# A change to a kernel

A Trainium2 kernel in Tile. Each change is traced through the code before it is run; then its result is given, and at the end why.

## The inputs

From the reference program:

~~~python
D_MODEL = 1024
BATCH = 1
SEQ = 512
DEPTH = 2
CHUNK = 64
N_MIXERS = 2
N_SB_LAYERS = (DEPTH + 1) // 2
N_TM_LAYERS = DEPTH // 2
SB_HEADS = 16
SB_HEAD_DIM = D_MODEL // SB_HEADS
SB_QBLOCK = 128
TM_CHUNK = 128
TM_GROUPS = 8
TM_GROUP_DIM = D_MODEL // TM_GROUPS
D_FF = -(-8 * D_MODEL // (3 * 256)) * 256
EPS = 1e-6
kernel_name = "hybrid_stickbreak_tokenmlp_swiglu"
_drawn_inputs = setup_inputs
def setup_inputs(seed: int = 0) -> dict:
    key = jax.random.key(seed)
    ks = jax.random.split(key, 24)
    D = D_MODEL
    def nrm(k, shape, s):
        return jax.random.normal(k, shape, jnp.float32) * s
    return {
        "x": nrm(ks[0], (BATCH, SEQ, D), 1.0),
        "c": nrm(ks[1], (BATCH, D), 1.0),
        "mix_ada_w": nrm(ks[2], (DEPTH, D, 3 * D), 0.5 * D ** -0.5),
        "mix_ada_b": nrm(ks[3], (DEPTH, 3 * D), 0.02),
        "mix_pre_g": 1.0 + nrm(ks[4], (DEPTH, D), 0.02),
        "mix_post_g": 1.0 + nrm(ks[5], (DEPTH, D), 0.02),
        "sb_w_qkv": nrm(ks[6], (N_SB_LAYERS, D, 3 * D), D ** -0.5),
        "sb_w_o": nrm(ks[7], (N_SB_LAYERS, D, D), D ** -0.5),
        "tm_w_in": nrm(ks[8], (N_TM_LAYERS, D, 2 * D), D ** -0.5),
        "tm_ln_g": 1.0 + nrm(ks[9], (N_TM_LAYERS, D), 0.02),
        "tm_w_s": nrm(ks[10], (N_TM_LAYERS, TM_GROUPS, TM_CHUNK, TM_CHUNK), TM_CHUNK ** -0.5),
        "tm_b_s": 1.0 + nrm(ks[11], (N_TM_LAYERS, TM_GROUPS, TM_CHUNK), 0.02),
        "tm_w_out": nrm(ks[12], (N_TM_LAYERS, D, D), D ** -0.5),
        "ffn_ada_w": nrm(ks[13], (DEPTH, D, 3 * D), 0.5 * D ** -0.5),
        "ffn_ada_b": nrm(ks[14], (DEPTH, 3 * D), 0.02),
        "ffn_pre_g": 1.0 + nrm(ks[15], (DEPTH, D), 0.02),
        "ffn_post_g": 1.0 + nrm(ks[16], (DEPTH, D), 0.02),
        "ffn_w_gate": nrm(ks[17], (DEPTH, D, D_FF), D ** -0.5),
        "ffn_w_up": nrm(ks[18], (DEPTH, D, D_FF), D ** -0.5),
        "ffn_w_down": nrm(ks[19], (DEPTH, D_FF, D), D_FF ** -0.5),
    }
def setup_inputs(seed=0):
    import zlib
    import numpy as np
    out = dict(_drawn_inputs(seed))
    spreads = {}
    factors = {'mix_pre_g': 5.84,
     'mix_post_g': 6.536,
     'tm_ln_g': 59.49,
     'tm_b_s': 52.241,
     'ffn_pre_g': 5.039,
     'ffn_post_g': 22.288}
    for name, (base, spread) in spreads.items():
        noise = np.random.default_rng([zlib.crc32(name.encode()), seed]).standard_normal(out[name].shape)
        drawn = base * np.exp(spread * noise) if base else spread * noise
        out[name] = __import__('jax').numpy.asarray(drawn.astype(out[name].dtype))
    for name, factor in factors.items():
        out[name] = (out[name] * factor).astype(out[name].dtype)
    return out
~~~

## The kernel

This version passes the check below.

~~~python
from contextlib import ExitStack
import numpy as np
import concourse.bass as bass
import concourse.tile as tile
from concourse import mybir
from concourse._compat import with_exitstack
F32 = mybir.dt.float32
F32R = mybir.dt.float32r
AF = mybir.ActivationFunctionType
ALU = mybir.AluOpType
P = 128
T = 512
NT = T // P
D = 1024
KD = D // P
DFF = 2816
KF = DFF // P
NPAIR = 8
EPS = 1e-6
BIG = -float(2.0**100)
@with_exitstack
def trunk(ctx: ExitStack, tc: tile.TileContext, A: dict, out: bass.AP):
    nc = tc.nc
    consts = ctx.enter_context(tc.tile_pool(name="consts", bufs=1))
    wraw = ctx.enter_context(tc.tile_pool(name="wraw", bufs=3))
    wpool = ctx.enter_context(tc.tile_pool(name="wpool", bufs=5))
    adap = ctx.enter_context(tc.tile_pool(name="adap", bufs=1))
    adas = ctx.enter_context(tc.tile_pool(name="adas", bufs=1))
    npool = ctx.enter_context(tc.tile_pool(name="npool", bufs=2))
    small = ctx.enter_context(tc.tile_pool(name="small", bufs=4))
    s4 = ctx.enter_context(tc.tile_pool(name="s4", bufs=24))
    psum = ctx.enter_context(tc.tile_pool(name="psum", bufs=1, space=bass.MemoryType.PSUM))
    uid = [0]
    last_sqrt = [None]
    def nm(s):
        uid[0] += 1
        return f"{s}_{uid[0]}"
    def slot(dt, name, a=2, b=512):
        return s4.tile([P, a, b], dt, tag="s4", name=nm(name))
    def bank(name, tag="b"):
        return psum.tile([P, 512], F32, tag=tag, bufs=6 if tag == "b" else 2, name=nm(name))
    pe = {"prev": None, "chain": False}
    def pe_op(b):
        if pe["chain"] and pe["prev"] is not None:
            tc.add_manual_dep(
                b.ins, pe["prev"].ins.name,
                mybir.DependencyInfo(mybir.DependencyClass.NoSync, mybir.DependencyReason.DATA),
                reason="order",
            )
        pe["prev"] = b
    def mm(o, l, r, start, stop):
        pe_op(nc.tensor.matmul(o, l, r, start=start, stop=stop, skip_group_check=True))
    def transpose(o, i):
        pe_op(nc.tensor.transpose(o, i, ident))
    def mm3(o, lh, ll, rh, rl, start, stop):
        mm(o, lh, rh, start, False)
        mm(o, lh, rl, False, False)
        mm(o, ll, rh, False, stop)
    def load(dst, src):
        nc.sync.dma_start(out=dst, in_=src)
    def split(hi, lo, src, hi_dve=False):
        if hi_dve:
            nc.vector.tensor_copy(hi, src)
        else:
            nc.scalar.activation(hi, src, AF.Copy)
        nc.vector.tensor_tensor(lo, src, hi.bitcast(F32), ALU.subtract)
    stream = []
    got = []
    LOOK = 3
    turn = [-1]
    wpools = [(wpool, 5)]
    def wemit():
        n = len(got)
        src, a, b, _ = stream[n]
        turn[0] = (turn[0] + 1) % sum(c for _, c in wpools)
        pool = wpools[0][0] if turn[0] < wpools[0][1] else wpools[1][0]
        raw = wraw.tile([P, a, b], F32, tag="raw", name=nm("raw"))
        load(raw[:], src)
        h = pool.tile([P, a, b], F32R, tag="wh", name=nm("wh"))
        l = pool.tile([P, a, b], F32R, tag="wl", name=nm("wl"))
        split(h[:], l[:], raw[:])
        got.append((h, l))
    taken = [0]
    def wget(src):
        n = taken[0]
        taken[0] += 1
        while len(got) < min(n + 1 + LOOK, len(stream)):
            wemit()
        assert stream[n][3] == src, (stream[n][3], src)
        return got[n]
    def wadd(key, a, b, *idx):
        ap = A[key]
        stream.append((ap[idx], a, b, (key,) + idx))
    wadd("wv", 2, 512, 0, 0)
    wadd("wqk", 8, P, 0, 0)
    wadd("wqk", 8, P, 0, 1)
    for j in range(1, 4):
        wadd("wv", 2, 512, 0, j)
    for j in range(4):
        wadd("wv", 2, 512, 1, j)
    for i in range(1, NPAIR):
        wadd("wqk", 8, P, i, 0)
        wadd("wqk", 8, P, i, 1)
    for k in range(KD):
        wadd("wo", 1, D, k)
    for l in range(2):
        for f in range(KF):
            wadd("wgu", 8, P, l, f, 0)
            wadd("wgu", 8, P, l, f, 1)
        for f in range(KF):
            wadd("wdown", 1, D, l, f)
        if l == 0:
            for m in range(6):
                wadd("win_u", 8, P, m)
            for hf in range(2):
                for j in range(4):
                    wadd("win_v", 2, 512, hf, j)
            for m in range(6, KD):
                wadd("win_u", 8, P, m)
            for k in range(KD):
                wadd("wout", 1, D, k)
    cc = wraw.tile([P, 8, P], F32, tag="raw", name="cc")
    load(cc[:, 0:5, :], A["consts"])
    cT = consts.tile([P, KD], F32, name="cT")
    load(cT[:], A["c"])
    cols = consts.tile([P, 4, KD], F32, name="cols")
    load(cols[:], A["cols"])
    x0 = []
    for tt in range(NT):
        xt = slot(F32, "x0", 1, 1024)
        load(xt[:, 0, :], A["x"][tt * P : (tt + 1) * P, :])
        x0.append(xt[:, 0, :])
    identt = consts.tile([P, P], F32, name="identt")
    nc.vector.tensor_copy(identt[:], cc[:, 0, :])
    ident = identt[:]
    cr = consts.tile([P, 5, P], F32R, name="cr")
    nc.vector.tensor_copy(cr[:], cc[:, 0:5, :])
    ident_r, tri_r, mask_r, ones_r, mones_r = [cr[:, i, :] for i in range(5)]
    epsb = consts.tile([P, 1], F32, name="epsb")
    nc.vector.memset(epsb[:], EPS)
    oneb = consts.tile([P, 1], F32, name="oneb")
    nc.vector.memset(oneb[:], 1.0)
    sc = consts.tile([P, KD], F32, name="sc")
    nc.scalar.activation(sc[:], cT[:], AF.Silu)
    lng = cols[:, 3, :]
    def ada_acc_gen(box, src, n, nk, bias_row=None):
        acc = adas.tile([P, 512], F32, tag="acc", bufs=2, name=nm("acc"))
        box.append(acc)
        nc.gpsimd.memset(acc[:, :n], 0.0)
        if bias_row is not None:
            load(acc[0:1, :n], bias_row)
        for q in range(KD // nk):
            raw = wraw.tile([P, nk, n], F32, tag="raw", name=nm("rawada"))
            load(raw[:], src[q])
            for k in range(nk):
                kk = q * nk + k
                nc.vector.scalar_tensor_tensor(
                    acc[:, :n], raw[:, k, :], sc[:, kk : kk + 1], acc[:, :n], ALU.mult, ALU.add
                )
                yield
    def ada_acc(*a):
        box = []
        for _ in ada_acc_gen(box, *a):
            pass
        return box[0]
    def ada_block(s, part, b, dst):
        c = slice(b * 512, (b + 1) * 512)
        box = []
        yield from ada_acc_gen(
            box, A["ada"][s, part, b], 512, 2, A["adab"][s, part, b : b + 1, :]
        )
        acc = box[0]
        h = adas.tile([P, 512], F32R, tag="acch", name=nm("acch"))
        l = adas.tile([P, 512], F32R, tag="accl", name=nm("accl"))
        split(h[:], l[:], acc[:])
        yield
        yield
        ps = bank("adaps", "p")
        mm(ps[:], ones_r, h[:], True, False)
        mm(ps[:], ones_r, l[:], False, True)
        if part == 0:
            nc.scalar.activation(dst[:, c], ps[:], AF.Copy)
            return
        g = adas.tile([P, 512], F32, tag="gv", name=nm("gv"))
        row = A["pre_g"] if part == 1 else A["post_g"]
        load(g[:], row[s : s + 1, c].to_broadcast([P, 512]))
        if part == 1:
            nc.vector.scalar_tensor_tensor(dst[:, c], ps[:], 1.0, g[:], ALU.add, ALU.mult)
        else:
            nc.vector.tensor_tensor(dst[:, c], ps[:], g[:], ALU.mult)
    class Bg:
        def __init__(self, s):
            self.s = s
            self.G = adap.tile([P, D], F32, tag="G", name=nm("G"))
            if s < 3:
                self.A = adap.tile([P, D], F32, tag="A", name=nm("A"))
                self.B = adap.tile([P, D], F32, tag="B", name=nm("B"))
            self.gen = self.run()
        def run(self):
            s = self.s
            for b in range(2):
                if s < 3:
                    yield from ada_block(s + 1, 1, b, self.A)
                    yield from ada_block(s + 1, 0, b, self.B)
                yield from ada_block(s, 2, b, self.G)
        def step(self, n=1):
            for _ in range(n):
                if next(self.gen, self) is self:
                    return
    def rms(parts, name):
        ss = small.tile([P, 1], F32, tag="ss", name=nm("ss"))
        if len(parts) == 2:
            nc.vector.tensor_tensor(ss[:], parts[0], parts[1], ALU.add)
            src = ss[:]
        else:
            src = parts[0]
        sd = small.tile([P, 1], F32, tag="sd", name=nm("sd"))
        last_sqrt[0] = nc.scalar.activation(
            sd[:], src, AF.Sqrt, bias=epsb[:], scale=1.0 / D
        )
        r = small.tile([P, 1], F32, tag="r", name=nm("r"))
        nc.vector.reciprocal(r[:], sd[:])
        return r
    def new_hT():
        return [
            (slot(F32R, "hTh"), slot(F32R, "hTl")) for _ in range(KD // 2)
        ]
    def hTk(hT, k, lo, n):
        h, l = hT[k // 2]
        return h[:, k % 2, lo : lo + n], l[:, k % 2, lo : lo + n]
    def boundary(s, tt, y, bg, xin, hT):
        sq = small.tile([P, 2], F32, tag="sq", name=nm("sq"))
        t = npool.tile([P, D], F32, tag="n", name=nm("t"))
        for hf in range(2):
            nc.scalar.activation(
                t[:, hf * 512 : (hf + 1) * 512], y[hf][:], AF.Square,
                accum_out=sq[:, hf : hf + 1],
            )
        r2 = rms([sq[:, 0:1], sq[:, 1:2]], "r2")
        for hf in range(2):
            c = slice(hf * 512, (hf + 1) * 512)
            nc.vector.scalar_tensor_tensor(
                t[:, c], y[hf][:], r2[:, 0:1], bg.G[:, c], ALU.mult, ALU.mult
            )
        x = xin[tt]
        nc.vector.tensor_tensor(x[:], x[:], t[:], ALU.add)
        if s == 3:
            load(out[tt * P : (tt + 1) * P, :], x[:])
            return
        h = t
        sx = small.tile([P, 1], F32, tag="sx", name=nm("sx"))
        nc.scalar.activation(h[:], x[:], AF.Square, accum_out=sx[:])
        r1 = rms([sx[:]], "r1")
        nc.vector.scalar_tensor_tensor(h[:], x[:], r1[:, 0:1], bg.A[:], ALU.mult, ALU.mult)
        nc.vector.tensor_tensor(h[:], h[:], bg.B[:], ALU.add)
        for q in range(2):
            ps = bank("tp")
            for k in range(4):
                kk = q * 4 + k
                transpose(ps[:, k * P : (k + 1) * P], h[:, kk * P : (kk + 1) * P])
            for k2 in range(2):
                th, tl = hT[q * 2 + k2]
                src = ps[:, k2 * 256 : (k2 + 1) * 256].rearrange("p (a b) -> p a b", a=2)
                split(
                    th[:, :, tt * P : (tt + 1) * P], tl[:, :, tt * P : (tt + 1) * P], src
                )
    def out_proj(s, nk, get_act, wkey, J, bg, xin, hT, nxt=(), pre=None):
        y = [[None, None] for _ in range(NT)]
        def step(k, tt, a, w, halves=(0, 1)):
            for hf in halves:
                if k == 0:
                    y[tt][hf] = bank("y", "p" if tt == 3 else "b")
                mm3(
                    y[tt][hf][:],
                    a[0][:, tt * P : (tt + 1) * P], a[1][:, tt * P : (tt + 1) * P],
                    w[0][:, 0, hf * 512 : (hf + 1) * 512],
                    w[1][:, 0, hf * 512 : (hf + 1) * 512],
                    k == 0, k == nk - 1,
                )
        npre = 0
        if pre is not None:
            npre, y[3] = len(pre["w"]), pre["y"]
        for k in range(nk - J):
            a = get_act(k)
            w = pre["w"][k] if k < npre else wget(wkey(k))
            for tt in range(NT - (k < npre)):
                step(k, tt, a, w)
        tail = [(k, get_act(k), wget(wkey(k))) for k in range(nk - J, nk)]
        if hT is not None and not hT:
            hT.extend(new_hT())
        for tt in range(NT):
            for hf in range(2):
                for k, a, w in tail:
                    step(k, tt, a, w, (hf,))
            if tt < 2:
                boundary(s, tt, y[tt], bg, xin, hT)
        for n, tt in enumerate((2, 3)):
            if nxt:
                nxt[n]()
            boundary(s, tt, y[tt], bg, xin, hT)
        for f in nxt[2:]:
            f()
    bg = Bg(0)
    b1 = consts.tile([P, KD], F32, name="b1")
    nc.vector.tensor_scalar(b1[:], cols[:, 0, :], 1.0, None, ALU.add)
    xhT = [slot(F32, "xhT") for _ in range(4)]
    for tt in range(NT):
        xt = x0[tt]
        junk = npool.tile([P, D], F32, tag="n", name=nm("junk"))
        sx = small.tile([P, 1], F32, tag="sx", name=nm("sx"))
        nc.scalar.activation(junk[:], xt, AF.Square, accum_out=sx[:])
        r1 = rms([sx[:]], "r1")
        nc.vector.tensor_scalar(xt, xt, r1[:, 0:1], None, ALU.mult)
        for q in range(2):
            ps = bank("tp0")
            for k in range(4):
                kk = q * 4 + k
                transpose(ps[:, k * P : (k + 1) * P], xt[:, kk * P : (kk + 1) * P])
            for k2 in range(2):
                nc.scalar.activation(
                    xhT[q * 2 + k2][:, :, tt * P : (tt + 1) * P],
                    ps[:, k2 * 256 : (k2 + 1) * 256].rearrange("p (a b) -> p a b", a=2),
                    AF.Copy,
                )
    hT = new_hT()
    Vh = [[slot(F32R, "Vh") for _ in range(2)] for _ in range(2)]
    Vl = [[slot(F32R, "Vl") for _ in range(2)] for _ in range(2)]
    def v_step(vb, hf, k, w):
        for tt in range(NT):
            a, b = hTk(hT, k, tt * P, P)
            mm3(vb[tt][:], a, b, w[0][:, k % 2, :], w[1][:, k % 2, :], k == 0, k == KD - 1)
    def v_evac(vb, hf):
        for tt in range(NT):
            split(Vh[hf][tt // 2][:, tt % 2, :], Vl[hf][tt // 2][:, tt % 2, :], vb[tt][:])
    vb = [bank("v0") for _ in range(NT)]
    pq0, pk0 = bank("pq"), bank("pk")
    onec = oneb[:, 0:1]
    def cols0(acc, off, k):
        ps = bank("ab0", "p")
        mm(ps[:, 0:1], acc[:, off : off + P], onec, True, True)
        mm(ps[:, 1:2], acc[:, off + P : off + 256], onec, True, True)
        Ac = small.tile([P, 1], F32, tag="Ac", name=nm("Ac"))
        Bc = small.tile([P, 1], F32, tag="Bc", name=nm("Bc"))
        nc.vector.tensor_scalar(
            Ac[:], ps[:, 0:1], b1[:, k : k + 1], cols[:, 2, k : k + 1], ALU.add, ALU.mult
        )
        nc.vector.tensor_scalar(Bc[:], ps[:, 1:2], cols[:, 1, k : k + 1], None, ALU.add)
        xk = xhT[k // 2][:, k % 2, :]
        nc.scalar.activation(xk, xk, AF.Identity, scale=Ac[:], bias=Bc[:])
        h, l = hTk(hT, k, 0, T)
        split(h, l, xk)
        return h, l
    wqk0 = None
    for k in range(KD):
        if k < 2:
            acc, off = ada_acc(A["ada0s"][k], 256, 4), 0
        elif k % 2 == 0:
            acc, off = ada_acc(A["ada0p"][k // 2 - 1], 512, 2), 0
        else:
            off = 256
        h, l = cols0(acc, off, k)
        if k % 2 == 0:
            wv = wget(("wv", 0, k // 2))
        v_step(vb, 0, k, wv)
        if wqk0 is None:
            wqk0 = (wget(("wqk", 0, 0)), wget(("wqk", 0, 1)))
        for w, pb in zip(wqk0, (pq0, pk0)):
            mm3(pb[:], w[0][:, k, :], w[1][:, k, :], h, l, k == 0, k == KD - 1)
    v_evac(vb, 0)
    bg.step(20)
    vb = [bank("v1") for _ in range(NT)]
    for k in range(KD):
        if k % 2 == 0:
            wv = wget(("wv", 1, k // 2))
        v_step(vb, 1, k, wv)
    v_evac(vb, 1)
    o8 = []
    with tc.tile_pool(name="att", bufs=1) as att, tc.tile_pool(name="att2", bufs=2) as att2:
        qk = {}
        def evac_q(i, pq):
            q = slot(F32R, "q")
            nc.scalar.activation(q[:, 0, :], pq[:], AF.Copy, scale=0.125)
            nc.vector.scalar_tensor_tensor(
                q[:, 1, :], pq[:], 0.125, q[:, 0, :].bitcast(F32), ALU.mult, ALU.subtract
            )
            qk[i] = [q]
        def evac_k(i, pk):
            kt = slot(F32R, "k")
            split(kt[:, 0, :], kt[:, 1, :], pk[:])
            qk[i].append(kt)
        early = {"y": [None, None], "w": []}
        def filler():
            for i in range(1, NPAIR):
                for e, evac in enumerate((evac_q, evac_k)):
                    pb = bank("pqk", "p")
                    w = wget(("wqk", i, e))
                    for k in range(KD):
                        h, l = hTk(hT, k, 0, T)
                        mm3(pb[:], w[0][:, k, :], w[1][:, k, :], h, l, k == 0, k == KD - 1)
                        if k == KD - 1:
                            evac(i, pb)
                        yield
            for k in range(NEARLY):
                w = wget(("wo", k))
                early["w"].append(w)
                for hf in range(2):
                    if k == 0:
                        early["y"][hf] = bank("y", "p")
                    c = slice(hf * 512, (hf + 1) * 512)
                    mm3(
                        early["y"][hf][:], o8[k][:, 0, 3 * P : T], o8[k][:, 1, 3 * P : T],
                        w[0][:, 0, c], w[1][:, 0, c], k == 0, False,
                    )
                    yield
        NEARLY = 4
        fgen = filler()
        def fill(n):
            for _ in range(n):
                next(fgen, None)
                bg.step(BGA)
        BGA = 1
        def attend(i):
            ob = []
            sps, zb = {}, {}
            vc = slice(i % 4 * P, (i % 4 + 1) * P)
            vhf = i // 4
            def layout(js):
                offs, N = {}, 0
                for j in js:
                    offs[j] = N
                    N += T - P * j
                return offs, N
            def scores(js):
                q, kt = qk[i]
                offs, N = layout(js)
                zs = [bank(f"z{js[0]}h0"), bank(f"z{js[0]}h1")]
                zb[js] = zs
                for j in js:
                    o, n = offs[j], T - P * j
                    ks = slice(j * P, (j + 1) * P)
                    for h in range(2):
                        r = slice(64 * h, 64 * h + 64)
                        mm3(
                            zs[h][:, o : o + n], kt[r, 0, ks], kt[r, 1, ks],
                            q[r, 0, j * P : T], q[r, 1, j * P : T], j == js[0], False,
                        )
                for h in range(2):
                    for j in js:
                        mm(zs[h][:, offs[j] : offs[j] + P], ident_r, mask_r, False, False)
                t = npool.tile([P, 2, 512], F32, tag="n", name=nm("t"))
                for h in range(2):
                    z = zs[h]
                    tn = t[:, h, :N]
                    nc.scalar.activation(tn, z[:, :N], AF.Abs)
                    with tc.issue_after(table.ins):
                        nc.scalar.activation(tn, tn, AF.Exp, scale=-1.0)
                    nc.scalar.activation(tn, tn, AF.Ln, bias=oneb[:])
                    nc.vector.scalar_tensor_tensor(tn, z[:, :N], 0.0, tn, ALU.max, ALU.add)
                    sp = att.tile(
                        [P, 2, N], F32R, tag=f"sp{js[0]}{h}",
                        bufs=2 if js[0] == 3 else 1, name=nm(f"sp{js[0]}h{h}"),
                    )
                    split(sp[:, 0, :], sp[:, 1, :], tn)
                    for j in js:
                        sps[j, h] = (sp, offs[j])
            avs = {}
            def weigh(js, h):
                offs, N = layout(js)
                z = zb[js][h]
                for p in range(2):
                    mm(z[:, :N], tri_r, sps[js[0], h][0][:, p, :], False, False)
                for j in js:
                    o, n = offs[j], T - P * j
                    for jj in range(3, j, -1):
                        spj, off = sps[jj, h]
                        for p in range(2):
                            mm(
                                z[:, o + (jj - j) * P : o + n], mones_r,
                                spj[:, p, off : off + T - P * jj], False, False,
                            )
                if h == 0:
                    avs["t"] = npool.tile([P, 2, 512], F32, tag="n", name=nm("a"))
                a = avs["t"]
                nc.scalar.activation(a[:, h, :N], z[:, :N], AF.Exp)
                ar = att2.tile([P, 2, 512], F32R, tag="ar", name=nm(f"ar{js[0]}h{h}"))
                split(ar[:, 0, :N], ar[:, 1, :N], a[:, h, :N], hi_dve=True)
                avs[js, h] = ar
            def values(js, h):
                offs, N = layout(js)
                ar = avs[js, h]
                if js[0] == 3:
                    ob.append(bank(f"av{h}"))
                for j in js:
                    o, n = offs[j], T - P * j
                    mm3(
                        ob[h][:, j * P : T],
                        Vh[vhf][j // 2][:, j % 2, vc], Vl[vhf][j // 2][:, j % 2, vc],
                        ar[:, 0, o : o + n], ar[:, 1, o : o + n],
                        js[0] == 3 and j == 3, j == 0,
                    )
            def finish():
                o = slot(F32R, "o")
                o8.append(o)
                for h in range(2):
                    r = slice(64 * h, 64 * h + 64)
                    split(o[r, 0, :], o[r, 1, :], ob[h][r, :])
            return scores, weigh, values, finish
        with tc.issue_after(last_sqrt[0].ins):
            table = nc.scalar.preload_act_table_set("natural_log_exp_and_others")
        pe["chain"] = True
        evac_q(0, pq0)
        evac_k(0, pk0)
        B31, B2, B0 = (3, 1), (2,), (0,)
        cur = attend(0)
        fill(4)
        cur[0](B31)
        fill(2)
        cur[0](B2)
        for i in range(NPAIR):
            scores, weigh, values, finish = cur
            fill(5)
            weigh(B31, 0)
            weigh(B31, 1)
            fill(2)
            weigh(B2, 0)
            weigh(B2, 1)
            values(B31, 0)
            values(B31, 1)
            scores(B0)
            values(B2, 0)
            values(B2, 1)
            fill(3)
            if i + 1 < NPAIR:
                cur = attend(i + 1)
                cur[0](B31)
            fill(2)
            weigh(B0, 0)
            weigh(B0, 1)
            fill(4)
            if i + 1 < NPAIR:
                cur[0](B2)
            values(B0, 0)
            values(B0, 1)
            finish()
        for _ in fgen:
            pass
        bg.step(99)
        pe["chain"] = False
    x = []
    for tt in range(NT):
        xt = slot(F32, "x", 1, 1024)
        load(xt[:, 0, :], A["x"][tt * P : (tt + 1) * P, :])
        x.append(xt[:, 0, :])
    wpool2 = ctx.enter_context(tc.tile_pool(name="wpool2", bufs=2))
    wpools.append((wpool2, 2))
    def act_split(src):
        t = slot(F32R, "as")
        split(t[:, 0, :], t[:, 1, :], src)
        return t[:, 0, :], t[:, 1, :]
    fpool = ctx.enter_context(tc.tile_pool(name="fpool", bufs=2))
    NH = 3
    class Ffn:
        def __init__(self, s, li, hT):
            self.s, self.li, self.hT = s, li, hT
            self.act = []
            self.ws = {}
        def w(self, f):
            if f not in self.ws:
                self.ws[f] = (wget(("wgu", self.li, f, 0)), wget(("wgu", self.li, f, 1)))
            return self.ws[f]
        def unit(self, f, lo, n):
            w = self.w(f)
            if n == T:
                g, u = bank("g"), bank("u")
                gp, up = g[:], u[:]
            else:
                g = bank("gu")
                gp, up = g[:, :n], g[:, n:]
            for pb, ww in ((gp, w[0]), (up, w[1])):
                for k in range(KD):
                    h, l = hTk(self.hT, k, lo, n)
                    mm3(pb, ww[0][:, k, :], ww[1][:, k, :], h, l, k == 0, k == KD - 1)
            if f // 2 == len(self.act):
                self.act.append(slot(F32, "act"))
            st = fpool.tile([P, 512], F32, tag="silu", name=nm("silu"))
            nc.scalar.activation(st[:, :n], gp, AF.Silu)
            nc.vector.tensor_tensor(
                self.act[f // 2][:, f % 2, lo : lo + n], st[:, :n], up, ALU.mult
            )
        def first(self):
            return [lambda f=f: self.unit(f, 0, 256) for f in range(NH)]
        def run(self, nhT, nxt):
            bg = Bg(self.s)
            for f in range(NH):
                self.unit(f, 256, 256)
            for f in range(NH, KF):
                self.unit(f, 0, T)
                bg.step(4)
            bg.step(99)
            out_proj(
                self.s, KF, lambda k: act_split(self.act[k // 2][:, k % 2, :]),
                lambda k: ("wdown", self.li, k), 4, bg, x, nhT, nxt,
            )
    gm = ctx.enter_context(tc.tile_pool(name="gm", bufs=1))
    u4 = []
    def u_unit(hT, m, lo, n, w):
        ub = bank("u")
        for k in range(KD):
            h, l = hTk(hT, k, lo, n)
            mm3(ub[:, :n], w[0][:, k, :], w[1][:, k, :], h, l, k == 0, k == KD - 1)
        if m // 2 == len(u4):
            u4.append(slot(F32, "u"))
        nc.scalar.activation(u4[m // 2][:, m % 2, lo : lo + n], ub[:, :n], AF.Gelu_apprx_tanh)
    NU = 6
    uw = {}
    def u_first(hT, ms):
        for m in ms:
            uw[m] = wget(("win_u", m))
            u_unit(hT, m, 0, 256, uw[m])
    def gmlp(hT, nhT, nxt):
        bg = Bg(2)
        wsr = wraw.tile([P, KD, P], F32, tag="raw", name="wsr")
        load(wsr[:], A["ws"])
        nc.gpsimd.memset(wsr[64:P, :, 0:64], 0.0)
        wsh = gm.tile([P, KD, P], F32R, name="wsh")
        wsl = gm.tile([P, KD, P], F32R, name="wsl")
        split(wsh[:], wsl[:], wsr[:])
        bsb = gm.tile([P, KD, P], F32, name="bsb")
        load(bsb[:].rearrange("p a b -> p (a b)"), A["bs"].to_broadcast([P, D]))
        for m in range(NU):
            u_unit(hT, m, 256, 256, uw[m])
            bg.step(2)
        vt = [slot(F32, "vt", 1, 1024) for _ in range(NT)]
        vn = []
        def v_mm(vb, tt, k, w):
            a, b = hTk(hT, k, tt * P, P)
            mm3(vb[tt][:], a, b, w[0][:, k % 2, :], w[1][:, k % 2, :], k == 0, k == KD - 1)
        def v_gelu(vb, tt, hf):
            nc.scalar.activation(
                vt[tt][:, 0, hf * 512 : (hf + 1) * 512], vb[tt][:], AF.Gelu_apprx_tanh
            )
        vb = [bank("v") for _ in range(NT)]
        for k in range(KD):
            if k % 2 == 0:
                wv = wget(("win_v", 0, k // 2))
            for tt in range(NT):
                v_mm(vb, tt, k, wv)
            bg.step(3)
        for tt in range(NT):
            v_gelu(vb, tt, 0)
        vb = [bank("v") for _ in range(NT)]
        for k in range(4):
            if k % 2 == 0:
                wv = wget(("win_v", 1, k // 2))
            for tt in range(NT):
                v_mm(vb, tt, k, wv)
            bg.step(3)
        tail = [wget(("win_v", 1, j)) for j in (2, 3)]
        for tt in range(NT):
            for k in range(4, KD):
                v_mm(vb, tt, k, tail[k // 2 - 2])
            v_gelu(vb, tt, 1)
            st = small.tile([P, 2, 6], F32, tag="bns", name=nm("bns"))
            for hf in range(2):
                nc.vector.bn_stats(st[:, hf, :], vt[tt][:, 0, hf * 512 : (hf + 1) * 512])
            mv = small.tile([P, 2], F32, tag="mv", name=nm("mv"))
            nc.vector.bn_aggr(mv[:], st[:])
            sd = small.tile([P, 1], F32, tag="sd", name=nm("sd"))
            nc.scalar.activation(sd[:], mv[:, 1:2], AF.Sqrt, bias=epsb[:])
            r = small.tile([P, 1], F32, tag="r", name=nm("r"))
            nc.vector.reciprocal(r[:], sd[:])
            nc.vector.tensor_scalar(
                vt[tt][:, 0, :], vt[tt][:, 0, :], mv[:, 0:1], r[:, 0:1], ALU.subtract, ALU.mult
            )
            vn.append((slot(F32R, "vnh", 1, 1024), slot(F32R, "vnl", 1, 1024)))
            split(vn[tt][0][:, 0, :], vn[tt][1][:, 0, :], vt[tt][:, 0, :])
        for m in range(NU, KD):
            u_unit(hT, m, 0, T, wget(("win_u", m)))
        for m in range(KD):
            um = u4[m // 2][:, m % 2, :]
            sv = bank("sv")
            for n in range(NT):
                mm3(
                    sv[:, n * P : (n + 1) * P],
                    vn[n][0][:, 0, m * P : (m + 1) * P], vn[n][1][:, 0, m * P : (m + 1) * P],
                    wsh[:, m, :], wsl[:, m, :], True, True,
                )
            t = fpool.tile([P, 512], F32, tag="silu", name=nm("svt"))
            nc.vector.scalar_tensor_tensor(
                t[:].rearrange("p (n t) -> p n t", n=NT),
                sv[:].rearrange("p (n t) -> p n t", n=NT), lng[:, m : m + 1],
                bsb[:, m : m + 1, :].to_broadcast([P, NT, P]), ALU.mult, ALU.add,
            )
            nc.vector.tensor_tensor(um, um, t[:], ALU.mult)
            bg.step(1)
        bg.step(99)
        out_proj(
            2, KD, lambda k: act_split(u4[k // 2][:, k % 2, :]), lambda k: ("wout", k),
            4, bg, x, nhT, nxt,
        )
    hT1, hT2, hT3 = [], [], []
    f0, f1 = Ffn(1, 0, hT1), Ffn(3, 1, hT3)
    hT1.extend(new_hT())
    out_proj(
        0, KD, lambda k: (o8[k][:, 0, :], o8[k][:, 1, :]), lambda k: ("wo", k),
        4, bg, x, hT1, f0.first(), early,
    )
    f0.run(
        hT2,
        [lambda a=a: u_first(hT2, range(a, a + 2)) for a in range(0, NU, 2)],
    )
    gmlp(hT2, hT3, f1.first())
    f1.run(None, ())
def _layout(i):
    f = np.ascontiguousarray
    def fout(w):
        m = w.shape[1] // P
        return w.reshape(KD, P, m, P).transpose(2, 1, 0, 3)
    def slabs(w):
        return w.reshape(-1, P, 1, w.shape[1])
    def vhalf(w):
        return w.reshape(4, 2, P, 2, 512).transpose(3, 0, 2, 1, 4)
    a = {}
    a["x"] = i["x"][0]
    a["c"] = i["c"][0].reshape(KD, P).T
    wqkv = i["sb_w_qkv"][0]
    a["wqk"] = np.stack([fout(wqkv[:, :D]), fout(wqkv[:, D : 2 * D])], 1)
    a["wv"] = vhalf(wqkv[:, 2 * D :])
    a["wo"] = slabs(i["sb_w_o"][0])
    a["wgu"] = np.stack(
        [
            np.stack([fout(i["ffn_w_gate"][l]), fout(i["ffn_w_up"][l])], 1)
            for l in range(2)
        ]
    )
    a["wdown"] = np.stack([slabs(i["ffn_w_down"][l]) for l in range(2)])
    a["win_u"] = fout(i["tm_w_in"][0][:, :D])
    a["win_v"] = vhalf(i["tm_w_in"][0][:, D:])
    a["wout"] = slabs(i["tm_w_out"][0])
    a["ws"] = i["tm_w_s"][0].transpose(2, 0, 1)
    a["bs"] = i["tm_b_s"][0].reshape(1, D)
    ada, adab = [], []
    for l in range(2):
        for n in ("mix", "ffn"):
            w, b = i[n + "_ada_w"][l], i[n + "_ada_b"][l]
            ada.append(w.reshape(4, 2, P, 3, 2, 512).transpose(3, 4, 0, 2, 1, 5))
            adab.append(b.reshape(3, 2, 512))
    a["ada"], a["adab"] = np.stack(ada), np.stack(adab)
    w = i["mix_ada_w"][0].reshape(KD, P, 3, KD, P)
    t = np.stack([w[:, :, 1], w[:, :, 0]], 3)
    s = t[:, :, :2].reshape(2, 4, P, 2, 256)
    a["ada0s"] = s.transpose(3, 0, 2, 1, 4)
    s = t[:, :, 2:].reshape(4, 2, P, 3, 512)
    a["ada0p"] = s.transpose(3, 0, 2, 1, 4)
    a["pre_g"] = np.stack([i["mix_pre_g"][0], i["ffn_pre_g"][0], i["mix_pre_g"][1], i["ffn_pre_g"][1]])
    a["post_g"] = np.stack(
        [i["mix_post_g"][0], i["ffn_post_g"][0], i["mix_post_g"][1], i["ffn_post_g"][1]]
    )
    b0 = i["mix_ada_b"][0]
    a["cols"] = np.stack(
        [
            b0[D : 2 * D].reshape(KD, P).T, b0[:D].reshape(KD, P).T,
            i["mix_pre_g"][0].reshape(KD, P).T, i["tm_ln_g"][0].reshape(KD, P).T,
        ],
        1,
    )
    r = np.arange(P)
    one = np.ones((P, P), np.float32)
    a["consts"] = np.stack(
        [
            np.eye(P, dtype=np.float32),
            np.where(r[:, None] >= r[None, :], -one, 0 * one),
            np.where(r[:, None] >= r[None, :], np.float32(BIG) * one, 0 * one),
            one,
            -one,
        ],
        1,
    )
    return {k: f(v) for k, v in a.items()}
def kernel(**inputs):
    import concourse.bacc as bacc
    from concourse.bass_utils import run_bass_kernel_spmd
    i = {k: np.asarray(v) for k, v in inputs.items()}
    nc = bacc.Bacc("TRN2", target_bir_lowering=False, num_devices=1, dynamic_dma_scratch_size=1024)
    arrays, aps = {}, {}
    for k, v in _layout(i).items():
        arrays["in_" + k] = v
        aps[k] = nc.dram_tensor("in_" + k, v.shape, mybir.dt.from_np(v.dtype), kind="ExternalInput").ap()
    out = nc.dram_tensor("out_0", (T, D), F32, kind="ExternalOutput").ap()
    with tile.TileContext(nc) as tc:
        trunk(tc, aps, out)
    r = run_bass_kernel_spmd(nc, [arrays], core_ids=[0])
    return r.results[0]["out_0"].reshape(1, T, D)
~~~

## The check

Each version is built for the chip and then run in the instruction-level simulator with its race detector on. The run must end, and the outputs must be finite and agree with the reference within bounds. A version can fail by a data race, a semaphore race, a deadlock, NaN or inf, wrong values, a read of memory that it has not written, or a refusal by the build. The simulator fills memory that was never written with NaN and refuses most reads of bytes that still belong to an earlier tile. Tile gives a tile its slot at its first write; tiles of one tag take their slots in the order in which the code first writes them, while other ready work may be reordered; a deadlock over slots is found when the kernel is built.

## Change 1, to the kernel above

~~~diff
--- before.py
+++ after.py
@@ -22,7 +22,7 @@
 def trunk(ctx: ExitStack, tc: tile.TileContext, A: dict, out: bass.AP):
     nc = tc.nc
     consts = ctx.enter_context(tc.tile_pool(name="consts", bufs=1))
-    wraw = ctx.enter_context(tc.tile_pool(name="wraw", bufs=3))
+    wraw = ctx.enter_context(tc.tile_pool(name="wraw", bufs=2))
     wpool = ctx.enter_context(tc.tile_pool(name="wpool", bufs=5))
     adap = ctx.enter_context(tc.tile_pool(name="adap", bufs=1))
     adas = ctx.enter_context(tc.tile_pool(name="adas", bufs=1))
@@ -143,33 +143,20 @@
     sc = consts.tile([P, KD], F32, name="sc")
     nc.scalar.activation(sc[:], cT[:], AF.Silu)
     lng = cols[:, 3, :]
-    def ada_acc_gen(box, src, n, nk, bias_row=None):
-        acc = adas.tile([P, 512], F32, tag="acc", bufs=2, name=nm("acc"))
-        box.append(acc)
-        nc.gpsimd.memset(acc[:, :n], 0.0)
-        if bias_row is not None:
-            load(acc[0:1, :n], bias_row)
-        for q in range(KD // nk):
-            raw = wraw.tile([P, nk, n], F32, tag="raw", name=nm("rawada"))
-            load(raw[:], src[q])
-            for k in range(nk):
-                kk = q * nk + k
-                nc.vector.scalar_tensor_tensor(
-                    acc[:, :n], raw[:, k, :], sc[:, kk : kk + 1], acc[:, :n], ALU.mult, ALU.add
-                )
-                yield
-    def ada_acc(*a):
-        box = []
-        for _ in ada_acc_gen(box, *a):
-            pass
-        return box[0]
+    def ada_stt(acc, w, kk):
+        nc.vector.scalar_tensor_tensor(
+            acc, w, sc[:, kk : kk + 1], acc, ALU.mult, ALU.add
+        )
     def ada_block(s, part, b, dst):
         c = slice(b * 512, (b + 1) * 512)
-        box = []
-        yield from ada_acc_gen(
-            box, A["ada"][s, part, b], 512, 2, A["adab"][s, part, b : b + 1, :]
-        )
-        acc = box[0]
+        acc = adas.tile([P, 512], F32, tag="acc", bufs=2, name=nm("acc"))
+        nc.gpsimd.memset(acc[:], 0.0)
+        load(acc[0:1, :], A["adab"][s, part, b : b + 1, :])
+        for k in range(KD):
+            raw = adas.tile([P, 512], F32, tag="raw", bufs=2, name=nm("rawada"))
+            load(raw[:], A["ada"][s, part, b, k])
+            ada_stt(acc[:], raw[:], k)
+            yield
         h = adas.tile([P, 512], F32R, tag="acch", name=nm("acch"))
         l = adas.tile([P, 512], F32R, tag="accl", name=nm("accl"))
         split(h[:], l[:], acc[:])
@@ -303,6 +290,16 @@
     bg = Bg(0)
     b1 = consts.tile([P, KD], F32, name="b1")
     nc.vector.tensor_scalar(b1[:], cols[:, 0, :], 1.0, None, ALU.add)
+    st0 = tc.tile_pool(name="st0", bufs=1)
+    stp = st0.__enter__()
+    def ada0_load(b):
+        raws = []
+        for q in range(2 if b < 2 else 4):
+            nk, n = (4, 256) if b < 2 else (2, 512)
+            raw = stp.tile([P, nk, n], F32, tag="ra", bufs=8, name=nm("ada0"))
+            load(raw[:], A["ada0s"][b, q] if b < 2 else A["ada0p"][b - 2, q])
+            raws.append(raw)
+        return raws
     xhT = [slot(F32, "xhT") for _ in range(4)]
     for tt in range(NT):
         xt = x0[tt]
@@ -335,10 +332,30 @@
     vb = [bank("v0") for _ in range(NT)]
     pq0, pk0 = bank("pq"), bank("pk")
     onec = oneb[:, 0:1]
-    def cols0(acc, off, k):
+    def ada0_first(raws):
+        ps = bank("ab0", "p")
+        for q, raw in enumerate(raws):
+            for k in range(4):
+                for e in range(2):
+                    kk = q * 4 + k
+                    mm(
+                        ps[:, e : e + 1], raw[:, k, e * P : (e + 1) * P], sc[:, kk : kk + 1],
+                        kk + e == 0, kk == KD - 1,
+                    )
+        return ps
+    def ada0_sum(raws, n, nk):
+        acc = adas.tile([P, 512], F32, tag="acc", bufs=2, name=nm("acc"))
+        nc.gpsimd.memset(acc[:, :n], 0.0)
+        for q, raw in enumerate(raws):
+            for k in range(nk):
+                ada_stt(acc[:, :n], raw[:, k, :], q * nk + k)
+        return acc
+    def cols0(acc, off):
         ps = bank("ab0", "p")
         mm(ps[:, 0:1], acc[:, off : off + P], onec, True, True)
         mm(ps[:, 1:2], acc[:, off + P : off + 256], onec, True, True)
+        return ps
+    def h0(ps, k):
         Ac = small.tile([P, 1], F32, tag="Ac", name=nm("Ac"))
         Bc = small.tile([P, 1], F32, tag="Bc", name=nm("Bc"))
         nc.vector.tensor_scalar(
@@ -349,23 +366,33 @@
         nc.scalar.activation(xk, xk, AF.Identity, scale=Ac[:], bias=Bc[:])
         h, l = hTk(hT, k, 0, T)
         split(h, l, xk)
-        return h, l
-    wqk0 = None
+    wv0, wqk0 = [], []
     for k in range(KD):
-        if k < 2:
-            acc, off = ada_acc(A["ada0s"][k], 256, 4), 0
-        elif k % 2 == 0:
-            acc, off = ada_acc(A["ada0p"][k // 2 - 1], 512, 2), 0
+        if k == 0:
+            ps0 = ada0_first(ada0_load(0))
+            wv0.append(wget(("wv", 0, 0)))
+            a1 = ada0_load(1)
+            wqk0 = (wget(("wqk", 0, 0)), wget(("wqk", 0, 1)))
+            a2 = ada0_load(2)
+            h0(ps0, 0)
+            acc, off = ada0_sum(a1, 256, 4), 0
+        elif k == 1:
+            h0(cols0(acc, 0), 1)
+            acc = ada0_sum(a2, 512, 2)
         else:
-            off = 256
-        h, l = cols0(acc, off, k)
-        if k % 2 == 0:
-            wv = wget(("wv", 0, k // 2))
-        v_step(vb, 0, k, wv)
-        if wqk0 is None:
-            wqk0 = (wget(("wqk", 0, 0)), wget(("wqk", 0, 1)))
+            if k % 2 == 0:
+                wv0.append(wget(("wv", 0, k // 2)))
+                p1, p2 = cols0(acc, 0), cols0(acc, 256)
+                h0(p1, k)
+                h0(p2, k + 1)
+                if k < 6:
+                    a2 = ada0_load(k // 2 + 2)
+                    acc = ada0_sum(a2, 512, 2)
+        v_step(vb, 0, k, wv0[k // 2])
         for w, pb in zip(wqk0, (pq0, pk0)):
+            h, l = hTk(hT, k, 0, T)
             mm3(pb[:], w[0][:, k, :], w[1][:, k, :], h, l, k == 0, k == KD - 1)
+    st0.__exit__(None, None, None)
     v_evac(vb, 0)
     bg.step(20)
     vb = [bank("v1") for _ in range(NT)]
@@ -400,6 +427,7 @@
                         if k == KD - 1:
                             evac(i, pb)
                         yield
+            bg.step(99)
             for k in range(NEARLY):
                 w = wget(("wo", k))
                 early["w"].append(w)
@@ -414,11 +442,13 @@
                     yield
         NEARLY = 4
         fgen = filler()
+        nfill = [0]
         def fill(n):
             for _ in range(n):
                 next(fgen, None)
-                bg.step(BGA)
-        BGA = 1
+                nfill[0] += 1
+                if nfill[0] % 3 == 0:
+                    bg.step(1)
         def attend(i):
             ob = []
             sps, zb = {}, {}
@@ -512,9 +542,9 @@
         evac_k(0, pk0)
         B31, B2, B0 = (3, 1), (2,), (0,)
         cur = attend(0)
-        fill(4)
+        fill(6)
         cur[0](B31)
-        fill(2)
+        fill(3)
         cur[0](B2)
         for i in range(NPAIR):
             scores, weigh, values, finish = cur
@@ -743,7 +773,7 @@
     for l in range(2):
         for n in ("mix", "ffn"):
             w, b = i[n + "_ada_w"][l], i[n + "_ada_b"][l]
-            ada.append(w.reshape(4, 2, P, 3, 2, 512).transpose(3, 4, 0, 2, 1, 5))
+            ada.append(w.reshape(KD, P, 3, 2, 512).transpose(2, 3, 0, 1, 4))
             adab.append(b.reshape(3, 2, 512))
     a["ada"], a["adab"] = np.stack(ada), np.stack(adab)
     w = i["mix_ada_w"][0].reshape(KD, P, 3, KD, P)
~~~

### Trace

1. The hunks in order.
 - `wraw` goes from 3 to 2 slots of 4 KiB.
 - `ada_acc_gen` is replaced by `ada_stt` and an inline loop. The loop has its own tag "raw" in `adas` (2 slots of 2 KiB).
 - New pool `st0`, tag "ra", 8 slots of 4 KiB, is filled by `ada0_load`.
 - `ada0_first` sums block 0 on the PE, `ada0_sum` sums on the VectorE, and `cols0` is split from `h0`.
 - The loop over k is rewritten and `st0` is exited after it.
 - `bg.step(99)` enters the filler before the early `wo` work. `fill` steps `bg` every third call, and the first fills become 6 and 3.
 - `_layout` reshapes `ada` by row blocks.

2. Space. `wraw` loses 4 KiB and `adas` gains 4 KiB, so the permanent pools keep their total. `st0` is 8 × 4 = 32 KiB and is gone before `att`/`att2` open. Those hold sp3 (2 heads × 2 × 4) 16, sp2 4, sp0 8 and ar 8, which is 36 KiB. The peak therefore stays where it was. No other pool opens between `st0.__enter__()` and its exit, so nesting is last in, first out.

3. Layout of `ada`. `w.reshape(KD, P, 3, 2, 512).transpose(2, 3, 0, 1, 4)` gives (3, 2, 8, 128, 512). `A["ada"][s, part, b, k]` is [128, 512], rows k·128 onward, and it meets `sc[:, k]`. The bias row is still loaded into row 0 after the memset. The sum over partitions with `ones_r` is unchanged.

4. Layout of the first layer. `ada0s` is (2, 2, P, 4, 256): `ada0_load(0)` and `(1)` take q = 0, 1. `ada0p` is (3, 4, P, 2, 512): load(2) takes index 0, columns of blocks 2 and 3. At k=2 `k // 2 + 2` is 3, index 1, blocks 4 and 5. At k=4 it is 4, index 2, blocks 6 and 7. At k=6 there is no load. No index leaves its range.

5. Does the right `acc` reach each block? k=0: `h0(ps0, 0)`, then `acc` = block 1. k=1: `h0(cols0(acc, 0), 1)`, then `acc` = blocks 2 and 3. k=2: p1 and p2 at offsets 0 and 256 feed h0 for 2 and 3, then `acc` is 4 and 5. k=4 does 4 and 5, then sums 6 and 7. k=6 does 6 and 7. Every `hTk(hT, k, 0, T)` is written before its `v_step`, the odd ones one trip earlier.

6. `ada0_first` interleaves two groups in one bank, columns 0 and 1. Could one clear the other? Start is `kk + e == 0`, true only for kk=0, e=0. The Trainium skill's PSUM page says a first_mm clears the written bits of the bank and that later matmuls without it overwrite where the bit is clear. So column 1 at kk=0 overwrites, and both columns add for kk 1..7. Disjoint columns make this the permitted form. Operands are fp32 raw [128, 128] and sc [128, 1] in SBUF, output in PSUM. Column 0 holds scale and column 1 shift, as `h0` reads them.

7. Bank tag "p", 2 slots: ps0, the bank of k=1, then p1 and p2 together at k=2, 4, 6. Two are live at most, and each pair is read by `h0` without needing any later bank. "b" holds four v0, pq and pk: six.

8. Tag "ra": loads 0, 1 and 2 take 2 + 2 + 4 = 8 slots. Load 3 takes the slots of blocks 0 and 1, freed by PE matmuls and by the sum at k=0. Load 4 takes those of load 2, freed by the sum at k=1. No reader waits on a later load.

9. Weights at start: `wget` for the second wqk emits through index 5, so wv03 needs the slot of wv00, in use through k=1. This emission now precedes `h0(ps0, 0)` in the code. Could ScalarE or VectorE stall there for ever? Its split is not ready until the slot is free, and other ready work may go ahead, so `h0` proceeds. v_step k=1 releases wv00 without index 5. Index 6 takes wv01 after k=3, index 7 wv02 after k=5, and wqk0 stays to k=7. wv03 is needed first at k=6.

10. Two `wraw` slots: a pending weight can fill one or both. In `gmlp`, six `uw` are held out of seven pairs, so win_v01 and win_v02 may hold both raws while `wsr` waits. Their splits need win_u slots, released by `u_unit(hT, m, 256, 256, uw[m])`, which reads nothing from `wsr`. The PE chain is off there, so no cycle arises.

11. Filler pace. Pair i+1's q is evacuated at yield 16i+8 and its k at 16i+16. Iteration i now begins at 9+16i, so k(i+1) arrives in `fill(2)` before `scores(B0)`, where formerly it came afterwards. Does "s4" overflow 24? Live at that point: hT 8, V 8, o i, and q, k of two pairs, 20+i. For i=3 that is 23. After i=3 the four V tiles of half 0 are dead, so i=4 gives 20, i=5 21, i=6 22. At i=7 hT has been released. It fits under the chained PE order.

12. Background. One Bg(0) has six blocks of 10 yields, 60 steps. 20 run before attention. By yield 112 another 37 have run, and the filler's `bg.step(99)` finishes the rest before `early["y"]` takes both "p" banks. Without it some adaps would meet held banks; with it none remain. Later steps return at once because `next(self.gen, self)` yields its default. The early `o8[k]`, k at most 3, is read from yield 113, in iteration 6, when o8 holds six.
 During the filler one pqk and one adaps bank alternate in two slots, each evacuated without later PE work.

13. `adas` tiles: acc has two slots, with readers that finish before the third is needed. raw has two, each read by one `ada_stt`. Writers precede every read: DMA fills the whole of each raw, and the memset covers `:n` of acc, with n = 256 or 512 matching the offsets used.

14. Forecast: no fault was found. The riskiest access is the s4 slot for k(i+1) at i=3, 23 of 24, closed by `vhf = i // 4` freeing half 0 afterwards. Next is the bank wait closed by `bg.step(99)` in the filler. A pass is expected, with residual doubt over slot scheduling at build.

Verdict before the run: it passes the check (chance of passing: 85 in 100).

### Result

The version passed the check.

## Why change 1 passed

A near version deadlocked:

~~~text
DeadlockException: Deadlock detected!
Tile gv_649_3814 (needed by I-3815, InstDMACopy from kernel.py::60) is waiting for a slot of tag 'gv' of pool 'adas' (bufs=1); all of that tag's slots are held by gv_486_2732.
Tile acc_687_4041 (needed by I-4042, InstMemset from kernel.py::149) is waiting for a slot of tag 'acc' of pool 'adas' (bufs=2); all of that tag's slots are held by acc_622_3657, acc_650_3817.
Tile wh_469_2642 (needed by I-2644, InstActivation from kernel.py::65) is waiting for a slot of tag 'wh' of pool 'wpool' (bufs=5); all of that tag's slots are held by wh_390_2163, wh_417_2327, wh_431_2423, wh_456_2582, wh_461_2597.
[cut]
~~~

From that version to this one (the hunks that bear on the fault; 6 others are left out):

~~~diff
--- before.py
+++ after.py
@@ -401,4 +428,5 @@
                             evac(i, pb)
                         yield
+            bg.step(99)
             for k in range(NEARLY):
                 w = wget(("wo", k))
~~~

The easiest place to break is the last background block's PSUM bank. `early["y"][hf] = bank("y", "p")` takes both "p" banks, at yields 113 and 114. They are released only after `boundary(s, tt, y[tt], ...)` for tt 3, which multiplies by `bg.G`. The sixth block writes the second half of that `G` from its own "p" bank.

With one step per three fills, 20 + 112 // 3 = 57 steps have run by yield 112. The block takes its bank on the 61st call, which would be fill 123. The new `bg.step(99)` makes that call just before the `wo` loop, so `adaps` precedes both y banks in tag order.

Without it, `adaps` waits for y and y waits for `G`. This is the near version. Its `gv_486` is loaded, but its reader, the multiply by `ps`, never runs. Only `acc_622` and `acc_650` hold "acc", so older accumulators were already read. That rules out an older block starved of its shared `wraw` loads. The `wh` wait is likely the PE order stalled behind that block. The cut message does not name the bank wait.

The rule, an in-order tag slot whose holder waits on a later taker, comes from the code and the stated Tile behaviour. The first kernel was protected by `BGA = 1`: all its steps ended long before yield 113.

The trace in hindsight. The forecast was right. Step 12 decided it: 37 steps by yield 112, then `bg.step(99)` ahead of `early["y"]`; the recount agrees, with exactly one `adaps` bank still outstanding. One detail of step 5 is false: of the odd blocks only 3, 5 and 7 are written one trip earlier, while block 1 is written by `h0(cols0(acc, 0), 1)` in trip 1 itself, still ahead of its `v_step`, so the step's conclusion stands. Step 14 ranked the s4 slot at 23 of 24 first and the bank wait second; the near version's deadlock shows the second was the one that fails when its line is missing. The pass settles the build doubts of steps 9, 10 and 11 on weight, raw and s4 slots. Step 6 rests on the PSUM page's rule for disjoint columns; a simulator pass does not settle it on the chip.

To carry over. When a change slows a background generator that shares a PSUM tag with long-lived accumulators, count its steps at the point where those accumulators take the last banks, and check that everything their release depends on has already taken its bank.
